# A change to a kernel

A Trainium2 kernel in raw Bass. Each change is traced through the code before it is run; then its result is given, and at the end why.

## The inputs

From the reference program:

~~~python
D_MODEL = 2048
BATCH = 1
SEQ = 256
DEPTH = 1
H_A = 8
DQK_A = 128
DV_A = 256
D_A = H_A * DV_A
QK_A = H_A * DQK_A
CHUNK = 64
CONV_K = 4
H_B = 16
D_NOPE = 128
D_ROPE = 64
D_HQK = D_NOPE + D_ROPE
D_VB = 128
D_B = H_B * D_VB
Q_LORA = 512
KV_LORA = 512
Q_BLOCK = 128
ROPE_THETA = 10000.0
EPS = 1e-6
NEG_INF = -1e30
SPLIT_SIZES = (QK_A, QK_A, D_A, D_A, H_A, H_A, D_A, Q_LORA, KV_LORA, D_ROPE, D_B, D_MODEL, D_MODEL)
N_IN = sum(SPLIT_SIZES)
MIX_WIDTH = D_MODEL
FOURIER_WIDTH = MIX_WIDTH // 2
N_FOURIER_GROUPS = 4
FOURIER_GROUP_DIM = FOURIER_WIDTH // N_FOURIER_GROUPS
ATTN_WIDTH = MIX_WIDTH - FOURIER_WIDTH
HEAD_DIM = 128
N_HEADS = ATTN_WIDTH // HEAD_DIM
WINDOW_DILATIONS = ((128, 1), (512, 4), (2048, 16))
D_FF = 4 * D_MODEL
IN_WIDTH = FOURIER_WIDTH + 3 * ATTN_WIDTH
RMS_EPS = 1e-6
_drawn_inputs = setup_inputs
def setup_inputs(seed=0):
    out = dict(first_inputs(seed))
    for name, value in second_inputs(seed + 1).items():
        if name != "x":
            out[name + "_2"] = value
    return out
def setup_inputs(seed=0):
    import zlib
    import numpy as np
    out = dict(_drawn_inputs(seed))
    spreads = {}
    factors = {'norm_g': 6.729,
     'mlstm_norm_g': 31.607,
     'q_lat_g': 8.0,
     'kv_lat_g': 8.0,
     'q_norm_g': 8.0,
     'k_norm_g': 8.0,
     'norm_mix_g_2': 19.491,
     'norm_mlp_g_2': 19.856,
     'norm_final_g_2': 7.493}
    for name, (base, spread) in spreads.items():
        noise = np.random.default_rng([zlib.crc32(name.encode()), seed]).standard_normal(out[name].shape)
        drawn = base * np.exp(spread * noise) if base else spread * noise
        out[name] = __import__('jax').numpy.asarray(drawn.astype(out[name].dtype))
    for name, factor in factors.items():
        out[name] = (out[name] * factor).astype(out[name].dtype)
    return out
~~~

## The kernel

This version passes the check below. Parts that the changes do not touch are left out, as marked.

~~~python
import concourse.bass as bass
from concourse import mybir
from contextlib import ExitStack, contextmanager
import numpy as np
P = 128
TOK, TT = 256, 2
D = 2048
KT = D // P
CW = 512
H_A, DK_A, DV_A = 8, 128, 256
H_B, D_NOPE, D_ROPE, D_HQK = 16, 128, 64, 192
H_2, HD_2 = 8, 128
# ... lines 13 to 20 left out
NORM_FULL = 8
NORM_LORA = 2
NORM_UP = 4
UP_W = 256
UP_CHUNKS = D // UP_W
UNITS = 1 + 4 * (4 + 4 + 8 + 4 + 2 + 8) + 14 + 4 * (4 + 4 + 4) + 4 * 8 + 4 * 4 + 4 * N_SLABS * 8
STEPS = 8
SUM_AT = (1, 2, 4, 5)
PAIRS = 2 * N_SLABS - 1
# ... lines 30 to 38 stand in the diff
    first = [UNITS_MLP + 32 * (q // 2) + 16 + STEPS * (q % 2) for q in range(PAIRS)]
    return units + [f + i for f in first for i in SUM_AT]
SUM_UNITS = _sum_units()
SUMS_IN = 2 * PAIRS_IN
def _pieces():
# ... lines 44 to 67 left out
    at = 0
# ... lines 69 to 86 left out
    for g, at in enumerate(((8, 0), (9, 0), (13, 0), (13, 1), (14, 0), (14, 1), (14, 3), (14, 4))):
# ... lines 88 to 94 left out
    def add(self, k=1):
        self.n += k
    def at(self, ahead=0):
        v = self.n + ahead
        return v if self.reg is None else self.reg * self.step + v
# ... lines 100 to 112 left out
def build(nc, stream, x_in, xt_in, consts_in, early_in, params_in, pos_in, dft_in, alibi_in, fg_in, wf_in, z_store, ga_store, gb_store,
# ... lines 114 to 118 left out
    with ctx:
# ... lines 120 to 127 left out
        a_hi, a_lo = a_both[:, :, 0, :], a_both[:, :, 1, :]
# ... lines 129 to 133 left out
        lat_hi = place("lat_hi", [P, 8, TOK], f32r, 144.25)
        lat_lo = place("lat_lo", [P, 8, TOK], f32r, 152.25)
        z1 = place("z1", [P, TT, D], f32, 160.25)
        z2 = place("z2", [P, TT, D], f32, 176.25)
# ... lines 138 to 147 left out
        joined = place("joined", [P, 4, CW], f32, 152.25)
# ... lines 149 to 152 left out
        ga = place("ga", [P, TT, D], f32, 112)
        gb = place("gb", [P, TT, D], f32, 128)
# ... lines 155 to 199 left out
        at = 192.25
# ... lines 201 to 204 left out
        at = -(-at * K // 32) * 32 / K
        stg = place("stg", [P, TT, CW], f32, at)
        stg2 = place("stg2", [P, TT, CW], f32, at + 4)
        at += 8
        drain = {2: stg2[:, 1, :], 3: stg[:, 0, :], 0: stg2[:, 0, :], 1: stg[:, 1, :]}
# ... lines 210 to 234 left out
        inv1 = little("inv1", [P, TT])
# ... lines 236 to 238 left out
        ml_ss = little("ml_ss", [P, TT])
        ml_r = little("ml_r", [P, TT])
        ml_t = little("ml_t", [P, TT])
        ml_ms = little("ml_ms", [P, TT])
        ml_f = little("ml_f", [P, TT])
# ... lines 244 to 266 left out
        bank_a = psum("bank_a")
        bank_b = psum("bank_b")
        parts = (tbank + [bank_a, bank_b], proj)
# ... lines 270 to 289 left out
        proj_read = sem("proj_read")
# ... lines 291 to 306 left out
        pow_done = sem("pow_done")
        pool_init = sem("pool_init")
        staged = sem("staged")
        sumsq = sem("sumsq")
# ... lines 311 to 326 left out
        gated = sem("gated")
        z_out = sem("z_out")
        z_full = sem("z_full")
        v_ready = sem("v_ready")
        ml_s = sem("ml_s")
        ml_e = sem("ml_e")
        ml_w = sem("ml_w")
        ml_p = sem("ml_p")
        ml_o = sem("ml_o")
        ml_q = sem("ml_q")
# ... lines 337 to 374 left out
        part_read = sem("part_read")
        m_copied = sem("m_copied")
        whole_added = sem("whole_added")
# ... lines 378 to 426 left out
        def _(pool):
# ... lines 428 to 430 left out
            nc.gpsimd.memset(v_a[:, :, :, DV_A:DV_A + 1], 1.0).then_inc(pool_init, 1)
# ... lines 432 to 434 left out
            def power(dst, src, width):
                asked.add()
                pool.wait_ge(pow_asked, asked.at())
                nc.gpsimd.tensor_tensor(dst, src, neg_half[:, 0:width], ALU.pow).then_inc(pow_done, 1)
            flat = lambda ap: ap.rearrange("p a b -> p (a b)")
# ... lines 440 to 447 stand in the diff
            for h in range(4, H_A):
                power(ml_f[:, :], ml_ms[:, :], TT)
                pool.wait_ge(z_full, 3 + h - 4)
                c = slice((h - 4) * CW, (h - 3) * CW)
                pool.dma_start(gb_store[:, :, c], z1[:, :, c]).then_inc(z_out, 16)
            pool.wait_ge(ml_done, H_A)
            for i, r in enumerate((slice(64, P), slice(0, 64))):
                nc.gpsimd.memset(k_rot[i][r, :], 0.0).then_inc(k_rot_clear, 1)
                pool.wait_ge(k_rot_clear, i + 1)
            for name in LATENT:
                h = slice(4 * int(name[1]), 4 * int(name[1]) + 4)
                if name[0] == "k":
                    power(flat(inv_k[:, :, :]), flat(ss_k[:, :, :]), TT * 4)
                if name[0] == "q":
                    asked.add()
                    pool.wait_ge(pow_asked, asked.at())
                    nc.gpsimd.tensor_tensor(inv_q[:, :, h], ss_q[:, :, h],
                                            neg_half[:, 0:TT * 4].rearrange("p (t h) -> p t h", t=TT),
                                            ALU.pow).then_inc(pow_done, 1)
# ... lines 467 to 471 left out
            pool.dma_start(ga[:, :, :], ga_store).then_inc(g_in[0], 16)
            pool.dma_start(gb[:, :, :], gb_store).then_inc(g_in[1], 16)
            pool.wait_ge(w_used, RING + FIRST_PIECE[1 + 4 * 30 + 14 + 4 * 8] + 1)
            pool.dma_start(yb[:, :, :], x_v).then_inc(x_again, 16)
            pool.wait_ge(gated, GATED_IN + 8)
# ... lines 477 to 481 left out
            for q in range(PAIRS):
# ... lines 483 to 490 left out
                for i, o in enumerate(END_ORDER):
                    pool.wait_ge(part_read, 5 * (PAIRS_IN + q) + 2 + i)
# ... lines 493 to 498 left out
        def _(pe):
# ... lines 500 to 526 left out
            def project(hi, lo, k0=0, pieces=NORM_FULL, slot=None, before=None, free=None):
                banks = [proj[2 * (chunk.n % 2) + t] for t in range(TT)]
                if free:
                    pe.wait_ge(*free)
                else:
                    wait(pe, proj_read, chunk.at(-1) * 2)
                for j in range(pieces):
                    if before:
                        before(j)
                    if piece.n:
                        pe.wait_ge(w_rest, piece.at(1))
                    s = place_of(piece.n) if piece.reg is None else piece.n % RING
                    for k in range(2):
                        if piece.n == 0:
                            pe.wait_ge((early_x, t_by_dve)[k], 1)
                            pe.wait_ge((early_rest, w_rest)[k], 1)
                        kt = k0 + 2 * j + k
                        wh, wl = hi_places[s][:, k * CW:(k + 1) * CW], lo_places[s][:, k * CW:(k + 1) * CW]
                        for t in range(TT):
                            ah, al = hi[:, kt, t * P:(t + 1) * P], lo[:, kt, t * P:(t + 1) * P]
                            first, end = j == 0 and k == 0, j == pieces - 1 and k == 1
                            nc.tensor.matmul(banks[t][:, :], ah, wh, start=first, stop=False)
                            nc.tensor.matmul(banks[t][:, :], ah, wl, start=False, stop=False)
                            last = nc.tensor.matmul(banks[t][:, :], al, wh, start=False, stop=end)
                    last.then_inc(w_used, 1)
                    piece.add()
                    if slot:
                        slot(j)
                chunk.add()
# ... lines 556 to 571 left out
            pe.sem_inc(w_used, RING)
# ... lines 573 to 577 left out
            project(a_hi, a_lo, before=lambda j: pe.wait_ge(t_by_dve, j + 1) if j else None)
# ... lines 579 to 594 left out
            def gates_slot(j):
# ... lines 596 to 601 left out
                if j == 5:
# ... lines 603 to 606 left out
                    nc.tensor.matmul(bank_a[:, 8:16], tri, lf[:, 1, :], start=False, stop=True).then_inc(f_sum, 1)
# ... lines 608 to 618 left out
            def stg_slot(j, n, by=by_dve, at=(1, 2)):
                if j == 1:
                    pe.wait_ge(staged, n)
                if j in at:
                    group(from_nat(stg, at.index(j)), by)
# ... lines 624 to 672 left out
            def pair_in(p):
                whole, mixed = parts_in[p % 2], parts_in[1 - p % 2]
                at = SUM_AT_IN[p]
                if p:
                    pe.wait_ge(part_read, 5 * (p - 1) + 1)
# ... lines 678 to 680 left out
                for step in range(STEPS):
                    kt = 2 * ORDER_IN[p][step]
                    if step == at[0]:
                        if p:
                            pe.wait_ge(part_read, 5 * p)
                        else:
                            pe.wait_ge(proj_read, chunk.at() * 2)
                    if step in at:
                        i = at.index(step)
                        sum_step(kt, whole, mixed, a_hi, a_lo, xs_hi[:, i], xs_lo[:, i], i + 1, i == 0, i == len(at) - 1)
                    elif step == STEPS - 1:
                        end_step(kt, whole, a_hi, a_lo)
                    else:
                        plain_step(kt, whole, a_hi, a_lo, first=step == 0)
                chunk.add(2)
            project_small()
            project(a_hi, a_lo, slot=lambda j: (gates_slot(j), stg_slot(j, 4, at=(1, 3))))
# ... lines 698 to 710 stand in the diff
                            pe.wait_ge(m_row, 1)
                        wait(pe, ml_done, h)
                        q, k = qk_t[:, h, :], qk_t[:, H_A + h, :]
                        nc.tensor.matmul(bank_a[:, 0:TOK], k[:, 0:P], q, start=True, stop=True)
                        nc.tensor.matmul(bank_a[:, TOK:TOK + P], k[:, P:TOK], q[:, P:TOK], start=True, stop=True)
                        nc.tensor.matmul(bank_b[:, 0:TOK], pick[:, h:h + 1].to_broadcast([P, P]), m_parts[:, :],
                                         start=True, stop=True).then_inc(ml_s, 1)
                    if j == 4:
                        pe.wait_ge(ml_p, h + 1)
                        if h == 0:
                            pe.wait_ge(v_ready, 8)
                            pe.wait_ge(pool_init, 4)
                        pt = stg2[:, 1, 0:384]
                        nc.tensor.matmul(bank_b[:, 0:DV_A + 1], pt[:, 0:P], v_a[:, 0, h, :], start=True, stop=True)
                        nc.tensor.matmul(bank_a[:, 0:DV_A + 1], pt[:, P:2 * P], v_a[:, 0, h, :], start=True, stop=False)
                        nc.tensor.matmul(bank_a[:, 0:DV_A + 1], pt[:, 2 * P:3 * P], v_a[:, 1, h, :], start=False,
# ... lines 727 to 733 stand in the diff
                    if kind == "r":
                        if part == 0:
                            pe.wait_ge(roped, m + 1)
                        group(from_nat(roped_of[m], part), by_act)
# ... lines 738 to 749 left out
            pe.wait_ge(ml_done, H_A)
            def scores_b(h):
# ... lines 752 to 755 left out
                tiles = ((0, P, 0), (1, TOK, P))
# ... lines 757 to 767 left out
            def values_b(h, n):
# ... lines 769 to 776 left out
                nc.tensor.matmul(bank_b[:, P:2 * P], pt[:, 2 * P:3 * P], v1, start=False, stop=True).then_inc(o_done, 1)
# ... lines 778 to 811 left out
            y_tail, y_head, y_before = turn(nat, lambda g: pe.wait_ge(gated, GATED_IN + 2 * (g // 2 + 1)))
# ... lines 813 to 917 left out
            def project_up(slot=None, before=None):
# ... lines 919 to 921 left out
                for j in range(0, NORM_UP, together):
                    if before:
                        before(j)
                    tiles = [[(4 * (j + i) + k, f, slice(k * UP_W + f * P, k * UP_W + (f + 1) * P))
# ... lines 926 to 959 left out
            def pair(q):
                whole, mixed = parts[q % 2], parts[1 - q % 2]
                if q:
                    pe.wait_ge(part_read, 5 * (PAIRS_IN + q - 1) + 1)
                else:
                    pe.wait_ge(t_by_dve, by_dve.at())
                for step in range(STEPS):
                    if q % 2 == 0:
                        pe.wait_ge(m_rest, up.at() - UP_CHUNKS + step + 1)
                    if step == SUM_AT[0]:
                        if q % 2 == 0:
                            pe.wait_ge(proj_read, chunk.at() * 2)
                        else:
                            pe.wait_ge(part_read, 5 * (PAIRS_IN + q))
# ... lines 974 to 983 left out
            for n in range(N_SLABS):
                for c in range(UP_CHUNKS):
                    up.add()
                    if n and c < 2:
                        pe.wait_ge(part_read, 5 * (PAIRS_IN + 2 * n - 1) + (3, 5)[c])
# ... lines 989 to 995 left out
                else:
                    pe.wait_ge(part_read, 5 * (PAIRS_IN + PAIRS - 1) + 1)
# ... lines 998 to 1002 left out
        def _(act):
# ... lines 1004 to 1010 left out
            def split(n=1):
                for _ in range(n):
# ... lines 1013 to 1028 left out
                    A(hi_places[s][:, 0:width], src, ACT.Copy).then_inc(w_rounded, 1)
                    piece.add()
            def pieces(n=NORM_FULL, slot=None, ahead=True):
                for j in range(n):
                    if ahead:
                        split()
                    if slot:
                        slot(j)
                done.add(n)
# ... lines 1038 to 1056 left out
            def square_sum(junk, src, dst):
                wait(act, sumsq, sums.at())
                A(junk, src, ACT.Square, accum_out=dst).then_inc(sumsq, 1)
# ... lines 1060 to 1073 left out
            def high_first(k):
# ... lines 1075 to 1077 left out
                A(hi_places[0][:, k * CW:(k + 1) * CW], raw[:, 0, k * CW:(k + 1) * CW],
                  ACT.Copy).then_inc((early_rounded, w_rounded)[k], 1)
# ... lines 1080 to 1082 left out
                A(a_hi[:, k, :], xt[:, k, :], ACT.Copy, scale=par_c("norm_g", k)).then_inc((early_rounded, t_hi)[k], 1)
# ... lines 1084 to 1101 left out
            def exp_slot(j):
# ... lines 1103 to 1106 left out
                if j == 13:
                    act.wait_ge(m_sum, 1)
                    A(expm[:, :, :], expm[:, :, :], ACT.Exp, scale=-1.0).then_inc(m_exp, 1)
# ... lines 1110 to 1116 left out
            def stage(inv, n):
# ... lines 1118 to 1121 left out
                act.sem_inc(staged, 1)
            act.wait_ge(pow_done, 1)
            def round_x_sums(i):
                act.wait_ge(ms_summed, i + 1)
                A(xs_hi[:, i, :, :], xs[:, :, :], ACT.Copy).then_inc(ms_rounded, 1)
# ... lines 1127 to 1134 left out
            tiles = Tally()
            def v_columns(t, i):
                return v_a[:, t, 2 * i:2 * i + 2, 0:DV_A]
            def take_v(p, n):
                act.wait_ge(whole_added, 4 * (p + 1))
                for t in range(TT):
                    A(v_columns(t, 2 + n), joined[:, 2 * t + n, :].rearrange("p (h d) -> p h d", h=2), ACT.Copy,
                      scale=inv1[:, t:t + 1]).then_inc(proj_read, 1)
                if n:
                    act.wait_ge(proj_read, chunk.at() * 2)
                    act.sem_inc(v_ready, 8)
            def take_o(p, n):
                act.wait_ge(whole_added, 4 * (p + 1))
                for t in range(TT):
                    if n == 0:
                        act.wait_ge(gated, tiles.at(2))
                        A(stg[:, t, :], joined[:, 2 * t, :], ACT.Sigmoid, scale=inv1[:, t:t + 1]).then_inc(proj_read, 1)
                    else:
                        A(stg2[:, t, :], joined[:, 2 * t + 1, :], ACT.Sigmoid, scale=inv1[:, t:t + 1]).then_inc(sig, 1)
                if n:
                    tiles.add(2)
            def take_z(p, n):
                act.wait_ge(whole_added, 4 * (p + 1))
                for t in range(TT):
# ... lines 1159 to 1167 stand in the diff
                        if p == 0 and step == 0 and j == 1:
                            act.wait_ge(trig_arg, 2)
                            A(sin[:, :, :], sin[:, :, :], ACT.Sin).then_inc(trig, 1)
                            A(cos[:, :, :], cos[:, :, :], ACT.Sin).then_inc(trig, 1)
                        if step == 0:
                            take(p - 1, j)
                        if step == SUM_AT_IN[p][-1] + 1 and j == 0:
                            act.wait_ge(w_used, done.at(RING))
                            if p >= 5:
                                act.wait_ge(gated, tiles.at(2))
                            A(joined[:, 0, :], parts_in[1 - p % 2][0][:, :], ACT.Copy).then_inc(m_copied, 1)
                    pieces(4 if step in SUM_AT_IN[p] else 2, slot=slot)
                chunk.add(2)
            pieces(2)
            A(small[:, :], banks()[0][:, 0:TOK], ACT.Copy).then_inc(proj_read, 2)
            for i in range(2):
                pieces(slot=(lambda j: (conv_slot(j), exp_slot(j))) if i == 0 else lambda j: exp_slot(8 + j))
                for t, b in enumerate(banks()):
                    A(v_columns(t, i), b[:, :].rearrange("p (h d) -> p h d", h=2), ACT.Copy,
# ... lines 1187 to 1218 stand in the diff
                    last.then_inc(proj_read, 1)
                if h >= 3:
                    act.wait_ge(proj_read, chunk.at() * 2)
                    act.sem_inc(z_full, 1)
            inv_cq, inv_ckv = inv_l[:, 0, :], inv_l[:, 1, :]
            copied = Tally()
            def out_group(dst, scale=None):
                b = transposed()
                copied.add()
                src = b[:, :]
                if scale is None:
# ... lines 1230 to 1236 stand in the diff
                    f = 4 * m + 2 * part
                    if kind == "r":
                        out_group(qr_t[:, f:f + 2, :])
                    elif kind == "q":
# ... lines 1241 to 1245 left out
                    else:
                        if part in (4, 6):
                            act.wait_ge(squared, 6 if part == 4 else 10)
                        high(a_hi, 2 * part, "ml_g", 2 * part, [bank_b] if part in ASIDE else tbank)
# ... lines 1250 to 1256 left out
            def place_key(h):
                if h < H_B:
                    act.wait_ge(t_by_act, copied.at())
                    r = slice(64 * (h % 2), 64 * (h % 2) + 64)
                    A(k_rot[h % 2][r, :], kr_t[r, h // 2, :], ACT.Copy).then_inc(k_rot_ready, 1)
            def heads_b(n):
                h, odd = divmod(n, 2)
                if not odd and h >= 0:
# ... lines 1265 to 1267 left out
                    A(stg2[:, h % 2, 0:384], b[:, 0:384], ACT.Copy).then_inc(t_by_act, 1)
                if odd and h + 1 < H_B:
# ... lines 1270 to 1272 left out
                    A(s[:, 0:P], s[:, 0:P], ACT.Exp, bias=nb[:, h % 2, 0:1], scale=inv_q[:, 0, h:h + 1],
                      accum_out=den[:, h % 2, 0:1])
                    A(s[:, P:384], s[:, P:384], ACT.Exp, bias=nb[:, h % 2, 1:2], scale=inv_q[:, 1, h:h + 1],
                      accum_out=den[:, h % 2, 1:2]).then_inc(p_ready, 1)
                    place_key(h + 2)
            def squares(c):
# ... lines 1279 to 1283 left out
                for t in range(TT):
                    A(squares_of[name][:, t, :], proj[t0 + t][:, :], ACT.Square,
                      scale=(inv_cq if name[0] in "rq" else inv_ckv)[:, t:t + 1]).then_inc(proj_read, 1)
            for c, name in enumerate(LATENT):
# ... lines 1288 to 1298 left out
                if name[0] == "v":
# ... lines 1300 to 1302 left out
                    A(v_b[:, 1, m * CW:(m + 1) * CW], banks()[1][:, :], ACT.Copy, scale=inv_ckv[:, 1:2]).then_inc(proj_read, 1)
# ... lines 1304 to 1311 left out
            for c in range(4):
# ... lines 1313 to 1319 left out
                for t, b in enumerate(banks()):
                    A(nat[:, t, c * CW:(c + 1) * CW], b[:, :], ACT.Copy).then_inc(proj_read, 1)
            act.wait_ge(g_in[0], 16)
            act.wait_ge(g_in[1], 16)
            for c in range(4):
                def slot(j, c=c):
# ... lines 1326 to 1329 left out
                    if j == 6:
                        act.wait_ge(gated, GATED_IN + 2 * c)
                        for t in range(TT):
                            A(stg[:, t, :], ga[:, t, c * CW:(c + 1) * CW], ACT.Sigmoid).then_inc(sig, 1)
                            A(stg2[:, t, :], gb[:, t, c * CW:(c + 1) * CW], ACT.Sigmoid).then_inc(sig, 1)
# ... lines 1335 to 1350 left out
            for i in range(4):
# ... lines 1352 to 1361 left out
                if i == 0:
                    act.wait_ge(pow_done, 19)
                stage(inv2, 7 + i)
            def heads_2(n):
                h, odd = divmod(n, 2)
                if not odd and h >= 0:
                    b = transposed()
                    wait(act, o_done, H_B + h - 1)
                    A(stg2[:, h % 2, :], b[:, :], ACT.Copy).then_inc(t_by_act, 1)
# ... lines 1371 to 1378 left out
            for i in range(2):
# ... lines 1380 to 1387 left out
                for t, b in enumerate(banks()):
                    A(v2[:, t, i * CW:(i + 1) * CW], b[:, :], ACT.Copy, scale=inv2[:, t:t + 1]).then_inc(proj_read, 1)
            for c in range(2):
# ... lines 1391 to 1398 left out
                for t, b in enumerate(banks()):
                    A(uf[:, t, c * CW:(c + 1) * CW], b[:, :], ACT.Copy, scale=inv2[:, t:t + 1]).then_inc(proj_read, 1)
            split()
            high(a_hi, 4)
            def dft_out(g):
                wait(act, f_r, g - 1)
                act.wait_ge(f_g, g + 1)
                A(g_sb[:, g % 2, :, :].rearrange("p a b -> p (a b)"), proj[g][:, :], ACT.Copy, scale=1.0 / FD).then_inc(f_ge, 1)
            def mapped(g):
                act.wait_ge(f_y, g + 1)
                A(a_hi[:, 8 + 2 * g:10 + 2 * g, :], bank_b[:, :].rearrange("p (a b) -> p a b", a=2),
                  ACT.Copy).then_inc(f_hi, 1)
# ... lines 1411 to 1432 left out
            def round_hidden(c):
                act.wait_ge(up_squared, up.at(c + 1))
                A(m_hi[:, 2 * c:2 * c + 2, :].rearrange("p a b -> p (a b)"), stg2[:, c % 2, :],
                  ACT.Copy).then_inc(m_rounded, 1)
# ... lines 1437 to 1521 left out
        def _(dve):
# ... lines 1523 to 1555 left out
            def pieces(n=NORM_FULL, slot=None):
                for j in range(n):
                    split()
                    if slot:
                        slot(j)
                done.add(n)
# ... lines 1562 to 1567 left out
            def low(hi, lo, kt, g=None, i=0, banks=tbank):
                his.add()
                dve.wait_ge(t_hi, his.at())
                b = banks[(tr.n - aside.n) % len(banks)]
                tr.add()
                if g is None:
                    last = V.tensor_tensor(lo[:, kt:kt + 2, :], b[:, :].rearrange("p (a b) -> p a b", a=2),
                                           hi[:, kt:kt + 2, :].bitcast(f32), SUB)
                else:
                    for f in range(2):
                        last = V.scalar_tensor_tensor(lo[:, kt + f, :], b[:, f * TOK:(f + 1) * TOK], par_c(g, i + f),
                                                      hi[:, kt + f, :].bitcast(f32), MUL, SUB)
                last.then_inc(t_by_dve, 1)
            def mean(dst, src, n):
                V.tensor_scalar(dst, src, 1.0 / n, EPS, MUL, ADD).then_inc(pow_asked, 1)
            dve.sem_inc(gated, 2)
# ... lines 1584 to 1589 left out
            def angles(t):
# ... lines 1591 to 1604 left out
                dve.sem_inc(trig_arg, 1)
# ... lines 1606 to 1639 left out
            dve.wait_ge(sumsq, 2)
# ... lines 1641 to 1658 left out
            def gates_slot(j):
                if j == 0:
                    dve.wait_ge(pow_done, 1)
# ... lines 1662 to 1699 left out
            def conv_slot(j, i):
                if j in (1, 3):
# ... lines 1702 to 1722 left out
                    dve.sem_inc(t_by_dve, 1)
# ... lines 1724 to 1752 left out
            tiles = Tally()
            def take_o(n):
                if n == 0:
                    return
                i = tiles.n // 2
                for t in range(TT):
                    tiles.add()
                    dve.wait_ge(sig, tiles.at())
                    chain(V.tensor_tensor(stg2[:, t, :], stg2[:, t, :], stg[:, t, :], MUL))
                    V.scalar_tensor_tensor(nat[:, t, i * CW:(i + 1) * CW], joined[:, 2 * t + 1, :], inv1[:, t:t + 1],
                                           stg2[:, t, :], MUL, MUL).then_inc(gated, 1)
                    dve.wait_ge(gated, tiles.at(2))
                    dve.sem_inc(proj_read, 1)
            def take_z(n):
                i = (tiles.n - 8) // 2
                for t in range(TT):
                    tiles.add()
                    dve.wait_ge(sig, tiles.at())
                    V.scalar_tensor_tensor(z1[:, t, i * CW:(i + 1) * CW], joined[:, 2 * t + n, :], inv1[:, t:t + 1],
                                           (stg, stg2)[n][:, t, :], MUL, MUL).then_inc(gated, 1)
# ... lines 1773 to 1780 stand in the diff
                    if p == 1:
                        dve.wait_ge(proj_read, chunk.at() * 2)
                    dve.wait_ge(m_copied, p + 1)
                    chain(V.tensor_tensor(m[:, 2, :], mixed[2][:, :], m[:, 0, :], ADD))
                    V.tensor_tensor(m[:, 1, :], mixed[1][:, :], m[:, 2, :], ADD).then_inc(dve_seq, 1)
                    seq.add()
                else:
                    chain(V.tensor_tensor(m[:, 2, :], mixed[3][:, :], m[:, 2, :], ADD))
                    V.tensor_tensor(m[:, 3, :], mixed[1][:, :], m[:, 2, :], ADD).then_inc(part_read, 1)
            def join_whole(p):
                whole = parts_in[p % 2]
                dve.wait_ge(dve_seq, seq.at())
                dve.wait_ge(part_read, 5 * p + 1)
                for i, o in enumerate(END_ORDER):
# ... lines 1795 to 1798 left out
                    V.tensor_tensor(joined[:, o, :], whole[o][:, :], joined[:, o, :],
                                    SUB if o in (1, 2) else ADD).then_inc(part_read, 1)
                dve.wait_ge(part_read, 5 * p + 5)
                dve.sem_inc(whole_added, 4)
            def pair_in(p):
                at = SUM_AT_IN[p]
                for step in range(STEPS):
                    def slot(j):
                        if p == 0 and step == 3 and j == 0:
                            rope_k()
                        if step == 0:
                            take(p - 1, j)
# ... lines 1811 to 1822 left out
            pieces(2)
            chunk.add()
            for i in range(2):
                pieces(slot=lambda j: v_slot(j, i))
# ... lines 1827 to 1849 stand in the diff
                    if j == 1:
                        dve.wait_ge(ml_s, h + 1)
                        V.scalar_tensor_tensor(e[:, 0:TOK], bank_b[:, 0:TOK], a_nat[:, 0, h:h + 1], mask, SUB,
                                               MAX).then_inc(ml_e, 1)
                        V.scalar_tensor_tensor(e[:, TOK:384], bank_b[:, P:TOK], a_nat[:, 1, h:h + 1], mask[:, 0:P], SUB,
                                               MAX).then_inc(ml_e, 1)
                    if j == 2:
                        dve.wait_ge(ml_w, h + 1)
                        V.scalar_tensor_tensor(pt, bank_a[:, 0:384], DK_A ** -0.5, e, MUL, MUL).then_inc(ml_p, 1)
                    if j == 4:
                        dve.wait_ge(ml_q, 2 * h + 2)
                        if h == 0:
                            dve.wait_ge(m_exp, 1)
                        for t, b in enumerate((bank_b, bank_a)):
                            V.tensor_scalar(ml_t[:, t:t + 1], b[:, DV_A:DV_A + 1], -1.0, None, MUL).then_inc(dve_seq, 1)
                            seq.add()
                        dve.wait_ge(dve_seq, seq.at())
                        for t, b in enumerate((bank_b, bank_a)):
                            chain(V.scalar_tensor_tensor(ml_r[:, t:t + 1], b[:, DV_A:DV_A + 1], expm[:, t, h:h + 1],
                                                         ml_t[:, t:t + 1], MAX, MAX))
                        chain(V.reciprocal(ml_r[:, :], ml_r[:, :]))
                        chain(V.tensor_tensor(ml_t[:, :], ml_r[:, :], ml_r[:, :], MUL))
# ... lines 1872 to 1878 stand in the diff
                            last = V.scalar_tensor_tensor(o, b[:, 0:DV_A], ml_r[:, t:t + 1], o, MUL, MUL)
                        last.then_inc(ml_done, 1)
                pieces(slot=slot)
                chunk.add()
# ... lines 1883 to 1889 left out
            def latent_behind(c, j):
# ... lines 1891 to 1931 left out
                if j == 1 and kind == "k":
                    dve.wait_ge(pow_done, (11, 12, 13, 15)[m])
# ... lines 1934 to 1965 left out
            def heads_b(n):
                h, odd = divmod(n, 2)
                if not odd:
# ... lines 1969 to 1977 left out
                    V.tensor_tensor(s, bank_a[:, 0:384], cst[:, CONSTS["attn_mask"]], ADD).then_inc(s_read, 1)
# ... lines 1979 to 1982 left out
                    if h % 4 == 0:
                        dve.wait_ge(pow_done, (14, 16, 17, 18)[h // 4])
# ... lines 1985 to 2013 left out
            for c in range(4):
                def slot(j, c=c):
# ... lines 2016 to 2019 left out
                    if j == 7:
                        for t in range(TT):
                            y = nat[:, t, c * CW:(c + 1) * CW]
                            dve.wait_ge(sig, 8 + 8 + 4 * c + 2 * t + 2)
                            V.tensor_tensor(y, y, stg[:, t, :], MUL).then_inc(dve_seq, 1)
                            seq.add()
                pieces(slot=slot)
                for t, b in enumerate(banks()):
                    y = nat[:, t, c * CW:(c + 1) * CW]
                    V.tensor_tensor(stg2[:, t, :], b[:, :], stg2[:, t, :], MUL).then_inc(proj_read, 1)
                    dve.wait_ge(proj_read, chunk.at(-1) * 2 + t + 1)
                    dve.wait_ge(dve_seq, seq.at())
                    V.tensor_tensor(y, y, stg2[:, t, :], ADD).then_inc(gated, 1)
            def add_chunk(c, other):
                for t, b in enumerate(banks()):
# ... lines 2035 to 2038 left out
                    dve.sem_inc(proj_read, 1)
# ... lines 2040 to 2045 left out
            def mean_of_chunks(n):
                dve.wait_ge(sumsq, n)
# ... lines 2048 to 2055 left out
            def heads_2(n):
                h, odd = divmod(n, 2)
                if not odd:
# ... lines 2059 to 2070 left out
                    V.scalar_tensor_tensor(s, bank_a[:, :], HD_2 ** -0.5, alibi[:, h, :], MUL, ADD).then_inc(s_read, 1)
# ... lines 2072 to 2135 left out
            def add_mixed(q, part):
# ... lines 2137 to 2139 left out
                if part == 0:
                    dve.wait_ge(w_used, done.at(RING + 4))
                    dve.wait_ge(m_copied, PAIRS_IN + q + 1)
# ... lines 2143 to 2150 left out
                else:
# ... lines 2152 to 2155 left out
                    V.tensor_tensor(w, mixed[1][:, :], u, ADD).then_inc(part_read, 1)
                    V.scalar_tensor_tensor(out(1, 0), u, inv3_neg[:, 1:2], out(1, 0), MUL, ADD)
                    dve.wait_ge(part_read, 5 * (PAIRS_IN + q) + 1)
# ... lines 2159 to 2168 left out
            def add_scaled(c):
                for t, b in enumerate(banks()):
# ... lines 2171 to 2174 left out
                    dve.sem_inc(proj_read, 1)
            def weigh(c):
                dve.wait_ge(fg_in_s, 16)
                dve.wait_ge(sumsq, 22 + 2 * (c + 1))
# ... lines 2179 to 2184 left out
            for n in range(N_SLABS):
                for c in range(UP_CHUNKS):
                    def slot(j):
# ... lines 2188 to 2198 left out
                        if n == 0 and c == 2 and j == 0:
                            dve.wait_ge(pow_done, 20)
# ... lines 2201 to 2206 left out
                    V.tensor_tensor(s.rearrange("p (f t) -> p f t", f=2), b,
                                    stg[:, c % 2, :].rearrange("p (f t) -> p f t", f=2), ADD).then_inc(proj_read, 2)
# ... lines 2209 to 2219 left out
            def last_chunk(t):
# ... lines 2221 to 2224 left out
                dve.wait_ge(sumsq, 22 + 7 + t)
                chain(V.tensor_reduce(ss1[:, t:t + 1], ss2[:, t, :], AX.X, ADD))
                mean(ms1[:, t:t + 1], ss1[:, t:t + 1], D)
                dve.wait_ge(pow_done, 21 + t)
# ... lines 2229 to 2235 left out
def _units(w):
    k, n = w.shape
    v = w.reshape(k // 512, 4, P, n // CW, CW).transpose(3, 0, 2, 1, 4)
    return v.reshape(-1, P, 4 * CW)
# ... lines 2240 to 2242 left out
def _pair_units(w, sum_at=SUM_AT, order=tuple(range(STEPS))):
    pairs = w.shape[1] // (2 * CW)
    v = w.reshape(STEPS, 2, P, pairs, 2, CW)
    r = np.empty((pairs, STEPS, P, 4, CW), w.dtype)
    for step in range(STEPS):
        blocks = ((0, 0), (1, 0), (1, 1), (0, 1)) if step in sum_at else ((0, 0), (0, 1), (1, 0), (1, 1))
        for b, (k, n) in enumerate(blocks):
            r[:, step, :, b, :] = v[order[step], k, :, :, n, :].transpose(1, 0, 2)
    return r.reshape(-1, P, 4 * CW)
def _stream(i):
    s = np.cumsum([0, 1024, 1024, 2048, 2048, 8, 8, 2048, 512, 512, 64, 2048, 2048, 2048])
    w = i["w_in"][0]
    q, k, v, o, gi, gf, z, cq, ckv, kr, zb, ga, gb = (w[:, s[n]:s[n + 1]] for n in range(13))
    parts = []
    small = np.concatenate([kr, gi, gf, np.zeros((D, P - 80), w.dtype)], axis=1)
    parts.append(small.reshape(KT, P, P).transpose(1, 0, 2).reshape(1, P, KT * P))
# ... lines 2259 to 2267 stand in the diff
    for kind, part in (("q", uq[:, :, :D_NOPE]), ("r", uq[:, :, D_NOPE:]), ("k", ukv[:, :, :D_NOPE]),
                       ("v", ukv[:, :, D_NOPE:])):
        latent[kind] = _units(part.reshape(LORA, -1))
    parts += [latent[name[0]][int(name[1]):int(name[1]) + 1] for name in LATENT]
    parts += [_units(i["w_a"][0]), _units(i["w_b"][0]), _units(i["w_out"][0])]
    w2 = i["w_in_2"][0]
    parts += [_units(w2[:, 1024:]), _units(w2[:, :1024]), _units(np.concatenate([i["w_out_2"][0][1024:], i["w_out_2"][0][:1024]], axis=0))]
    for n in range(N_SLABS):
        parts.append(_units_up(i["w_up_2"][0][:, n * D:(n + 1) * D]))
        down = i["w_down_2"][0][n * D:(n + 1) * D, :]
        parts.append(_pair_units(down) if n < N_SLABS - 1 else
                     np.concatenate([_pair_units(down)[:STEPS], _units(down)[STEPS:]], axis=0))
    r = np.concatenate(parts, axis=0)
    assert r.shape == (UNITS, P, 2 * PIECE), r.shape
    return r
def _params(i):
    r = np.zeros((P, N_PARAMS), np.float32)
    col = lambda v: v.reshape(-1, P).T
    for name, v in (("norm_g", col(i["norm_g"][0])), ("ml_g", col(i["mlstm_norm_g"][0])),
                    ("q_lat_g", col(i["q_lat_g"][0])), ("kv_lat_g", col(i["kv_lat_g"][0])),
# ... lines 2288 to 2348 left out
~~~

## The check

Each version is built for the chip and then run in the instruction-level simulator with its race detector on. The run must end, and the outputs must be finite and agree with the reference within bounds. A version can fail by a data race, a semaphore race, a deadlock, NaN or inf, wrong values, a read of memory that it has not written, or a refusal by the build. The simulator fills memory that was never written with NaN and refuses most reads of bytes that still belong to an earlier tile.

## Change 1, to the kernel above

~~~diff
--- before.py
+++ after.py
@@ -30,9 +30,9 @@
 END_ORDER = (2, 3, 0, 1)
 UNITS_MLP = UNITS - N_SLABS * 32
 UNITS_IN = 1 + 4 * 6
-PAIRS_IN = 7
+PAIRS_IN = 8
 GROUPS_IN = (1, 4)
-SUM_AT_IN = [(2, 5)] + [(3, 5)] * 4 + [(2, 5)] * 2
+SUM_AT_IN = [(2, 5)] + [(3, 5)] * 4 + [(2, 5)] * 3
 ORDER_IN = [(0, 2, 1, 3, 5, 4, 6, 7) if at[0] == 2 else (0, 2, 3, 1, 5, 4, 6, 7) for at in SUM_AT_IN]
 def _sum_units():
     units = [UNITS_IN + STEPS * p + i for p in range(PAIRS_IN) for i in SUM_AT_IN[p]]
@@ -440,8 +440,10 @@
             power(inv1[:, :], ms1[:, :], TT)
             pool.wait_ge(z_full, 1)
             pool.dma_start(z_store, z1[:, :, :]).then_inc(z_out, 16)
+            for h in range(2):
+                power(ml_f[:, :], ml_ms[:, :], TT)
             power(flat(inv_l[:, :, :]), flat(ms_l[:, :, :]), 2 * TT)
-            for h in range(4):
+            for h in range(2, 4):
                 power(ml_f[:, :], ml_ms[:, :], TT)
             pool.wait_ge(z_full, 2)
             pool.dma_start(ga_store, z2[:, :, :]).then_inc(z_out, 16)
@@ -698,13 +700,10 @@
             project(a_hi, a_lo, slot=lambda j: gates_slot(8 + j))
             for p in range(PAIRS_IN):
                 pair_in(p)
-            project(a_hi, a_lo, free=(part_read, 5 * (PAIRS_IN - 1) + 1))
-            pe.wait_ge(part_read, 5 * PAIRS_IN)
-            project(a_hi, a_lo, slot=lambda j: stg_slot(j, 5))
             def mlstm_slot(h):
                 def slot(j):
-                    if h == 0:
-                        stg_slot(j, 6)
+                    if h in (1, 2):
+                        stg_slot(j, 4 + h)
                     if j == 1:
                         if h == 0:
                             pe.wait_ge(qk_ready, 8)
@@ -727,7 +726,9 @@
                                          stop=True).then_inc(ml_o, 1)
                 return slot
             for h in range(H_A):
-                project(a_hi, a_lo, slot=mlstm_slot(h))
+                if h == 1:
+                    pe.wait_ge(part_read, 5 * PAIRS_IN)
+                project(a_hi, a_lo, slot=mlstm_slot(h), free=None if h else (part_read, 5 * (PAIRS_IN - 1) + 3))
             a_first = []
             def latent_slot(c, j):
                 for kind, m, part in LATENT_GROUPS[c, j]:
@@ -1159,9 +1160,14 @@
                     act.wait_ge(gated, tiles.at(2))
                     A((stg, stg2)[n][:, t, :], joined[:, 2 * t + n, :], ACT.Sigmoid, scale=inv1[:, t:t + 1]).then_inc(sig, 1)
                 tiles.add(2)
+            def take_g(p, n):
+                act.wait_ge(whole_added, 4 * (p + 1))
+                for t in range(TT):
+                    A(z2[:, t, n * CW:(n + 1) * CW], joined[:, 2 * t + n, :], ACT.Copy,
+                      scale=inv1[:, t:t + 1]).then_inc(proj_read, 1)
             def take(p, n):
                 if p >= 0:
-                    (take_v if p < 1 else take_o if p < 5 else take_z)(p, n)
+                    (take_v if p < 1 else take_o if p < 5 else take_z if p < 7 else take_g)(p, n)
             def pair_in(p):
                 for step in range(STEPS):
                     def slot(j):
@@ -1187,32 +1193,34 @@
                       scale=inv1[:, t:t + 1]).then_inc(proj_read, 1)
             for p in range(PAIRS_IN):
                 pair_in(p)
+            def head_slot(h, j):
+                if j == 1:
+                    act.wait_ge(ml_e, 2 * h + 2)
+                    A(stg2[:, 0, 0:384], stg2[:, 0, 0:384], ACT.Exp, scale=-1.0).then_inc(ml_w, 1)
+                if j == 4:
+                    act.wait_ge(ml_o, h + 1)
+                    for t, b in enumerate((bank_b, bank_a)):
+                        A(stg[:, t, 0:DV_A], b[:, 0:DV_A], ACT.Square, accum_out=ml_ss[:, t:t + 1]).then_inc(ml_q, 1)
             for i in range(2):
                 def lat_slot(j, i=i):
                     if i == 0 and j < 2:
                         take(PAIRS_IN - 1, j)
-                    if i == 0 and j == 4:
-                        act.wait_ge(gated, tiles.at(2))
                     if i and 1 <= j <= 2:
                         high(lat_hi, 2 * (j - 1), "q_lat_g", 2 * (j - 1))
+                    head_slot(i, j)
                 pieces(slot=lat_slot)
+                act.wait_ge(ml_q, 2 * (i + 1))
                 stage(inv1, 5 + i)
                 for t in range(TT):
                     square_sum(stg2[:, t, :], stg[:, t, :], ss_l[:, i, t:t + 1])
-            for h in range(H_A):
+            for h in range(2, H_A):
                 def slot(j, h=h):
-                    if h == 0 and 1 <= j <= 2:
+                    if h == 2 and 1 <= j <= 2:
                         high(lat_hi, 2 + 2 * j, "kv_lat_g", 2 * (j - 1))
-                    if j == 1:
-                        act.wait_ge(ml_e, 2 * h + 2)
-                        A(stg2[:, 0, 0:384], stg2[:, 0, 0:384], ACT.Exp, scale=-1.0).then_inc(ml_w, 1)
-                    if j == 4:
-                        act.wait_ge(ml_o, h + 1)
-                        for t, b in enumerate((bank_b, bank_a)):
-                            A(stg[:, t, 0:DV_A], b[:, 0:DV_A], ACT.Square, accum_out=ml_ss[:, t:t + 1]).then_inc(ml_q, 1)
+                    head_slot(h, j)
                 pieces(slot=slot)
                 dst = z2 if h < 4 else z1
-                if h == 0:
+                if h == 4:
                     act.wait_ge(z_out, 16)
                 for t, b in enumerate(banks()):
                     last = A(dst[:, t, (h % 4) * CW:(h % 4 + 1) * CW], b[:, :], ACT.Copy, scale=inv1[:, t:t + 1])
@@ -1230,7 +1238,7 @@
                     A(dst.rearrange("p a b -> p (a b)"), src, ACT.Copy).then_inc(t_by_act, 1)
                 else:
                     A(dst.rearrange("p a b -> p (a b)"), src, ACT.Copy, scale=scale).then_inc(t_by_act, 1)
-            act.wait_ge(pow_done, 2)
+            act.wait_ge(pow_done, 4)
             act.wait_ge(ml_done, H_A)
             def latent_slot(c, j):
                 for kind, m, part in LATENT_GROUPS[c, j]:
@@ -1773,8 +1781,10 @@
                     dve.wait_ge(gated, tiles.at(2))
                     dve.sem_inc(proj_read, 1)
             def take(p, n):
-                if p >= 1:
+                if 1 <= p < 7:
                     (take_o if p < 5 else take_z)(n)
+                if p == 6 and n:
+                    dve.sem_inc(z_full, 1)
             def join_mixed(p, part):
                 mixed, m = parts_in[1 - p % 2], joined
                 if part == 0:
@@ -1827,23 +1837,17 @@
                 chunk.add()
             for p in range(PAIRS_IN):
                 pair_in(p)
-            for i in range(2):
-                def lat_slot(j, i=i):
-                    if i == 0 and j < 2:
-                        take(PAIRS_IN - 1, j)
-                        if j:
-                            dve.sem_inc(z_full, 1)
-                    if i and 1 <= j <= 2:
-                        low(lat_hi, lat_lo, 2 * (j - 1), "q_lat_g", 2 * (j - 1))
-                pieces(slot=lat_slot)
-                chunk.add()
             mask = cst[:, CONSTS["ml_mask"]]
             dve.wait_ge(cst_ready, 16)
             for h in range(H_A):
                 def slot(j, h=h):
-                    if h == 0 and 1 <= j <= 2:
+                    if h == 1 and 1 <= j <= 2:
+                        low(lat_hi, lat_lo, 2 * (j - 1), "q_lat_g", 2 * (j - 1))
+                    if h == 2 and 1 <= j <= 2:
                         low(lat_hi, lat_lo, 2 + 2 * j, "kv_lat_g", 2 * (j - 1))
-                    if h == 0 and j == 0:
+                    if h == 1 and j == 0:
+                        dve.wait_ge(sumsq, 4)
+                    if h == 2 and j == 0:
                         dve.wait_ge(sumsq, 6)
                         mean(ms_l[:, :, :], ss_l[:, :, :], LORA)
                     e, pt = stg2[:, 0, 0:384], stg2[:, 1, 0:384]
@@ -1872,7 +1876,7 @@
                         chain(V.tensor_tensor(ml_t[:, :], ml_t[:, :], ml_ss[:, :], MUL))
                         mean(ml_ms[:, :], ml_t[:, :], DV_A)
                     if j == 5:
-                        dve.wait_ge(pow_done, 3 + h)
+                        dve.wait_ge(pow_done, 2 + h if h < 2 else 3 + h)
                         chain(V.tensor_tensor(ml_r[:, :], ml_f[:, :], ml_r[:, :], MUL))
                         for t, b in enumerate((bank_b, bank_a)):
                             o = nat[:, t, h * DV_A:(h + 1) * DV_A]
@@ -2259,9 +2263,9 @@
     small = parts.pop()
     parts += [_units(q), _units(k), small, _units(v[:, :2 * CW])]
     columns = lambda a, b, c: np.concatenate([a[:, c * CW:(c + 1) * CW], b[:, c * CW:(c + 1) * CW]], axis=1)
-    pairs = [v[:, 2 * CW:]] + [columns(o, z, c) for c in range(4)] + [zb[:, :2 * CW], zb[:, 2 * CW:]]
+    pairs = [v[:, 2 * CW:]] + [columns(o, z, c) for c in range(4)] + [zb[:, :2 * CW], zb[:, 2 * CW:], ga[:, :2 * CW]]
     parts += [_pair_units(pairs[p], SUM_AT_IN[p], ORDER_IN[p]) for p in range(PAIRS_IN)]
-    parts += [_units(cq), _units(ckv), _units(ga), _units(gb)]
+    parts += [_units(cq), _units(ckv), _units(ga[:, 2 * CW:]), _units(gb)]
     latent = {}
     uq = i["w_uq"][0].reshape(LORA, H_B, D_HQK)
     ukv = i["w_ukv"][0].reshape(LORA, H_B, D_NOPE + 128)
~~~

### Trace

**1. Hunks.**
- Constants: `PAIRS_IN` 7 to 8, and `SUM_AT_IN` gains one more `(2, 5)`.
- Pool: two `ml_f` powers move ahead of the `inv_l` power.
- PE: the two latent projections merge into heads 0 and 1, and the `free` waits change.
- Act: `take_g` is new (`joined` to `z2`); `head_slot` is factored out; the heads loop starts at 2; `wait_ge(z_out, 16)` moves from h=0 to h=4; one `gated` wait goes; `pow_done` 2 becomes 4.
- DVE: `z_full` is raised inside `take`, the lat loop goes, a `sumsq` wait is added, and the `pow_done` index changes.
- Stream: `ga`'s first half becomes pair 7.

**2. Units and chunks.** Before: 7·2 chunks, then cq, ckv and 8 of ga/gb, making 24. After: 8·2, then cq, ckv, two of ga and four of gb, also 24. A pair holds 8 units and so do two plain chunks, so `r.shape == (UNITS, ...)` still holds. The PE's eight `mlstm_slot` projections meet cq, ckv, ga2, ga3, gb0..3 in that order, which is also the order of `_stream`.

**3. PSUM at the end of pair 7.** The old cq freed its banks at count 5·6+1, the mixed read of p=6, so `parts_in[1]` is `proj`. For p=7, `whole` is then `proj`, and `mixed` is the tbank, bank_a and bank_b set. Chunks before the pairs are 4+1+2=7, plus 16 makes 23, which is odd, so h=0 uses `proj[2]`, `proj[3]`. `END_ORDER = (2, 3, 0, 1)` puts these reads at +2 and +3, and `free` is `5 * (PAIRS_IN - 1) + 3` = 38. bank_a and bank_b, used at j=1, were read by +1. h=1 uses `proj[0:2]` after `part_read` 40. These agree.

**4. `proj_read`.** Pair 7 owes four. `take_g` gives two per n for n=0,1, so four. DVE's `take` does nothing for p=7. At h=1 the PE's `chunk.at(-1) * 2` covers the pair, and act supplies it in slots j=0,1 of h=0 after `whole_added` 32. No cycle appears.

**5. Pool powers.** Requests on DVE: ms1 (1), h0 (2), h1 (3), `ms_l` at h=2 j=0 (4), h2 (5), h3 (6). Pool order: inv1, h0, h1, inv_l, h2, h3. `2 + h if h < 2 else 3 + h` gives 2, 3, 5, 6. Act's wait of 4 is inv_l. Later totals stay the same. Pool waits `z_full` 1 before h0's power, and DVE raises it inside pair 7, before h=0.

**6. `stg` and `stg2`.** Does the removed `gated` wait leave `stg` open? `take_z(6)` runs at step 0 of p=7, and `if p >= 5: act.wait_ge(gated, tiles.at(2))` at step 6 of p=7 now covers it. In h=0, act's `square_sum` writes `stg2` after `ml_o` 1, so the `pt` matmuls have finished. DVE's next `e` at h=1 follows `sumsq` 4, and at h=2 it follows `sumsq` 6. At h=1 the PE transposes `stg` at j=1,2, and act's squares into `stg` at j=4 wait `ml_o` 2, a later PE instruction. The new `ml_q` wait precedes `stage`, so the squares finish before their junk is overwritten.

**7. `joined` over `lat_lo`.** Both start at 152.25 and take 8 KiB. `take_g` reads `joined` in h=0; DVE's `low` writes `lat_lo` in h=1 at j=1. The PE's h=1 project waits for the `proj_read` of pair 7 first, its transposes follow, act's `high` follows those, and `low` waits `t_hi`. Ordered.

**8. Deadlock.** DVE at h=1 j=0 waits `sumsq` 4, which needs PE chunk h=0 complete. All h=0 splits and slots on DVE lie earlier. At h=2 the wait for 6 needs chunk h=1, likewise earlier. Act's `high` at h=1 needs `staged` 5, which act raised itself at the end of h=0. No loop.

**9. `z2` as a target.** `take_g` writes columns 0,1 of `z2`, heads 2,3 write columns 2,3 (`h % 4`), and `ga_store` reads after `z_full` 2, which act raises at h=3 behind `proj_read`. `z2` ends at 192.25. Its earlier tenants are in placements left out, so nothing is claimed about them.

**10. The moved `z_out` wait.** `z1` is read by `pool.dma_start(z_store, z1[:, :, :]).then_inc(z_out, 16)`. Heads 4..7 overwrite `z1`, so the wait at h=4 does precede the first overwrite. Which increments can meet it, though? Pool runs: `wait_ge(z_full, 1)`, the z DMA, powers h0, h1, inv_l, h2, h3, `wait_ge(z_full, 2)`, then `pool.dma_start(ga_store, z2[:, :, :]).then_inc(z_out, 16)`. Nothing printed between them waits on `z_out`; those lines appear whole in the diff context.

Act raises `z_full` to 2 at the end of h=3, through `if h >= 3: ... act.sem_inc(z_full, 1)`. Only after that does it go through the pieces of h=4 and reach `act.wait_ge(z_out, 16)`. By then the ga DMA may be issued, and its 16 goes to the same semaphore. Before the change the wait stood at the end of h=0, before `z_full` 2 could exist, so only the z DMA could meet it.

**11. Does anything else order the two DMAs?** Both are issued from Pool. The Trainium skill's DMA page states that DMAs through one queue are not ordered in completion, and that two DMAs in flight sharing a semaphore can pass a wait early, each engine's +1 filling the count. Powers on Pool complete without reference to the z DMA. No act, PE or DVE wait on `z_out` stands between. So 16 may be made from z and ga increments mixed, or from ga alone, and act would then write `z1[:, t, 0:CW]` while the z DMA may still read it. In time the z DMA has about four heads of lead, so values would likely be right, but the order is not established.

**12. Later `z_out` uses.** The gb DMAs add 16 each; their waits are in omitted lines and the total is unchanged at 6·16. Act tests the value 16 only once.

**13. Weighing.** Counts, banks, staging buffers and power order agree. The one fault is the wait for `z_out` 16 at h=4, which two unordered increments can meet. It arises from program order on every schedule, because `z_full` 2 is raised before the wait. A possible data race on `z1` follows only from that ambiguous wait. The forecast is a semaphore race on `z_out`; the doubt is whether the detector takes DMAs of one Pool queue as ordered.

Verdict before the run: it fails with a semaphore race (chance of passing: 22 in 100).

### Result

The version failed with a semaphore race.

~~~text
SemaphoreRace: Activation (I-13095) waits for semaphore $156 z_out >= 16, which can be met by Pool (I-921) (incremented it to 16) and also by Pool (I-933) (incremented it to 32): on hardware the wait may pass after either.
~~~

## Trying a fix

Steps 10 and 11 found it: Activation's wait for `z_out` 16 at h=4 can meet the z DMA (I-921) or the ga DMA (I-933). The wait must precede the `z_full` increment that releases ga; h=3 is the latest such head and still precedes every `z1` overwrite.

~~~diff
--- before.py
+++ after.py
@@ -1221,5 +1221,5 @@
                 pieces(slot=slot)
                 dst = z2 if h < 4 else z1
-                if h == 4:
+                if h == 3:
                     act.wait_ge(z_out, 16)
                 for t, b in enumerate(banks()):
~~~

At h=3 the wait stands before `act.sem_inc(z_full, 1)`, so the ga DMA's 16 is ordered after it and only the z DMA can supply the count. No cycle arises, since that DMA needs only `z_full` 1, raised by DVE in pair 7. Totals and placements stay unchanged. The remaining risk is a second fault behind this one, such as an earlier tenant of `z2` or a left-out wait, but the traced counts agree. Chance of passing: 86 in 100.

The patched version passed the check.

The pass bears out the cause: with the wait at h=3, only the z DMA can supply `z_out` 16. The patch cures the fault and keeps the rest of the change. It gives up one head of the room between the z DMA and Activation's wait; a semaphore of its own for the z DMA would allow the wait at h=4. The patched version was not run on a chip.

## Why change 1 failed

The deciding rule is in the message: a wait must not be one that either of two unordered increments can meet. An increment that the wait does not count is safe when it is ordered after the wait, or after the increments counted; the ga DMA's was neither. The Trainium skill's DMA page agrees: DMAs are not ordered in completion by a shared queue, and two in flight on one semaphore can pass a wait early. Before the change the wait at h=0 preceded the release of the ga DMA.

On a chip. Activation could therefore overwrite `z1` under the z DMA. The long lead of that DMA likely makes this rare; not run.

The trace in hindsight. Step 10 decided it, by setting the h=4 wait against the `z_full` increment at h=3; step 11 supplied the DMA rule. Both deciding points hold, but two remarks in step 11 are off. By the Trainium skill's DMA page, a DMA issued from Pool posts its +1 from all 16 engines, each after that engine's earlier writes, so "from ga alone" is not supported; the mixed count is enough for the fault. The lead of "about four heads" is too short: the z DMA is released in pair 7 and the overwrite comes at the end of h=4. Steps 9 and 12 rest partly on left-out lines, and step 3 infers `parts_in` without seeing its definition. The result settles step 13's doubt: the checker does not take the two Pool DMAs as ordered. The possible overwrite of `z1` named there is absent from the patched version. Its pass also supports the bank, count and staging closures of steps 2 to 8, in the simulator only.

To carry over. When a wait on a semaphore shared by several DMAs is moved later, check whether the next DMA that increments that semaphore can by then have been issued, whichever engine releases it. If it can, and the wait does not count its increment, that increment must be ordered after the increments that the wait counts, or go to a semaphore of its own; a common issuing queue does not give that order.
